# A change to a kernel

A Trainium2 kernel in Tile. Each change is traced through the code before it is run; then its result is given, and at the end why.

## The inputs

From the reference program:

~~~python
D_MODEL = 1024
BATCH = 1
SEQ = 512
DEPTH = 2
GRID_W = 64
CTX_LEN = 256
N_BRANCH = 4
BRANCH_W = 512
RW_HEADS = 8
RW_HEAD = 64
RW_C = RW_HEADS * RW_HEAD
RW_DECAY_LORA = 64
RW_ICLR_LORA = 64
RW_GN_EPS = 64e-5
RW_SHIFT_W = 3 * RW_C + RW_DECAY_LORA + RW_ICLR_LORA
CONV_CH = 512
CONV_K = 31
CONV_LN_EPS = 1e-5
WA_HEADS = 8
WA_KV_HEADS = 2
WA_HEAD = 64
WA_GROUP = WA_HEADS // WA_KV_HEADS
WINDOW = 128
BLOCK = 128
WA_SCALE = WA_HEAD ** -0.5
MLA_HEADS = 8
MLA_Q_RANK = 256
MLA_KV_RANK = 128
MLA_NOPE = 64
MLA_ROPE = 32
MLA_V = 64
MLA_SCALE = (MLA_NOPE + MLA_ROPE) ** -0.5
ROPE_BASE = 10000.0
NORM_EPS = 1e-6
IN_SPLITS = (
    ("rw", RW_SHIFT_W),
    ("cv_glu", 2 * CONV_CH),
    ("wa_q", WA_HEADS * WA_HEAD),
    ("wa_k", WA_KV_HEADS * WA_HEAD),
    ("wa_v", WA_KV_HEADS * WA_HEAD),
    ("mla_dq", MLA_Q_RANK),
    ("mla_dkv", MLA_KV_RANK),
    ("mla_kr", MLA_ROPE),
    ("z", N_BRANCH * BRANCH_W),
    ("gate", N_BRANCH * D_MODEL),
)
~~~

The reference program's inputs, by name, type and shape:

~~~text
x: float32 [1, 512, 1024]
c: float32 [1, 1024]
ctx: float32 [1, 256, 1024]
c_ctx: float32 [1024]
norm_w: float32 [2, 1024]
ada_w: float32 [2, 1024, 3072]
ada_b: float32 [2, 3072]
w_in: float32 [2, 1024, 10016]
rwkv_mu: float32 [2, 1664]
rwkv_w0: float32 [2, 2, 512]
rwkv_w_up: float32 [2, 2, 64, 512]
rwkv_a0: float32 [2, 2, 512]
rwkv_a_up: float32 [2, 2, 64, 512]
rwkv_k_k: float32 [2, 512]
rwkv_k_a: float32 [2, 512]
rwkv_r_k: float32 [2, 8, 64]
rwkv_gn_w: float32 [2, 512]
rwkv_gn_b: float32 [2, 512]
conv_w: float32 [2, 31, 512]
conv_b: float32 [2, 512]
conv_ln_w: float32 [2, 512]
conv_ln_b: float32 [2, 512]
attn_sink: float32 [2, 8]
mla_q_norm: float32 [2, 256]
mla_q_up: float32 [2, 256, 768]
mla_kv_norm: float32 [2, 128]
mla_kv_up: float32 [2, 128, 1024]
w_branch: float32 [2, 4, 512, 1024]
w_out: float32 [2, 1024, 1024]
final_norm_w: float32 [1024]
~~~

## The kernel

This version passes the check below. Parts that the changes do not touch are left out, as marked.

~~~python
import math
from contextlib import ExitStack
import numpy as np
import concourse.bass as bass
import concourse.tile as tile
from concourse import mybir
F32 = mybir.dt.float32
F32R = mybir.dt.float32r
BF16 = mybir.dt.bfloat16
AF = mybir.ActivationFunctionType
ALU = mybir.AluOpType
AX = mybir.AxisListType
PSUM = bass.MemoryType.PSUM
DRAM = bass.MemoryType.DRAM
D = 1024
KT = 8
TC, TX = 256, 512
TT_ = TC + TX
NL = 2
SEG_C, SEG_X = (0, TC), (TC, TT_)
C0 = math.exp(-0.5)
NCH = TT_ // 64
NCC = TC // 64
GT, GC, NG = 256, 4, 3
HALVES = [32 * h + 16 * m + j for m in range(2) for h in range(2) for j in range(16)]
TILES = {}
def _tile_columns():
    cols = []
    def add(name, lst):
        TILES[name] = len(cols)
        cols.append(list(lst) + [-1] * (128 - len(lst)))
# ... lines 32 to 63 left out
def branch_rows(b, i):
    if b == 2:
        return list(range(64 * i, 64 * i + 64)) + list(range(64 * (4 + i), 64 * (4 + i) + 64))
    return list(range(128 * i, 128 * i + 128))
COLS = _tile_columns()
NT = len(COLS)
PAR = {}
def _par_layout():
    off = 0
    for name, n in (("nw", 8), ("adab", 24), ("mu", 13), ("w0", 8), ("a0", 8), ("kk", 4), ("ka", 4),
                    ("rk", 4), ("gnw", 4), ("gnb", 4), ("cb", 4), ("clw", 4), ("clb", 4), ("qn", 2),
                    ("kvn", 1), ("sink", 8), ("cw", 124), ("fnw", 8)):
        PAR[name] = (off, n)
        off += n
    return off
NPAR = _par_layout()
CST = {}
def _constants():
# ... lines 82 to 84 left out
    def add(name, a):
        nonlocal off
        CST[name] = (off, a.shape[1])
        parts.append(a.astype(f))
        off += a.shape[1]
# ... lines 90 to 93 left out
    add("mask", np.tile(np.concatenate([strict, incl], 1), (2, 1)))
    add("blk", np.kron(np.eye(2), np.ones((64, 64))))
    add("ones", np.ones((128, 128)))
    add("scan", np.tile((np.arange(GT) % 64 != 0).astype(f)[None], (128, 1)))
    add("sel", (np.arange(128)[:, None] % 32 == np.arange(2)[None, :]).astype(f))
    return np.concatenate(parts, 1)
CONST = _constants()
NCONST = CONST.shape[1]
def _rope_tables():
# ... lines 103 to 105 left out
    def tab(q4):
        freqs = (np.float32(10000.0) ** (-np.arange(q4, dtype=f) / f(q4))).astype(f)
        cos, sin = np.zeros((4 * q4, TX), f), np.zeros((4 * q4, TX), f)
        for h in range(2):
            ang = pos[h][None, :] * freqs[:, None]
            for m in range(2):
                rows = slice(2 * q4 * h + q4 * m, 2 * q4 * h + q4 * (m + 1))
                cos[rows] = np.cos(ang)
                sin[rows] = np.sin(ang) * (-1 if m == 0 else 1)
        return cos, sin
# ... lines 116 to 121 left out
    return np.concatenate([np.tile(c, (2, 1)), np.tile(s, (2, 1)), m, lo, hi], 1).astype(f)
ROPE = _rope_tables()
def pack(inp):
    f = np.float32
    A = {k: np.asarray(v) for k, v in inp.items()}
# ... lines 127 to 143 left out
    out["w_up"] = np.tile(up.reshape(NL, 4, 64, 512), (1, 1, 2, 1))
# ... lines 145 to 150 left out
    def put(name, a):
        o, n = PAR[name]
        par[:, :, o:o + n] = a.reshape(NL, n, 128).transpose(0, 2, 1)
# ... lines 154 to 168 left out
class Net:
    def __init__(self, es, tc, a, out, taps=None):
        self.es, self.tc, self.nc, self.a, self.out = es, tc, tc.nc, a, out
        self.taps = taps or {}
        self.uid = 0
        nc = self.nc
        self.cp = es.enter_context(tc.tile_pool(name="const", bufs=1))
        self.hp = es.enter_context(tc.tile_pool(name="hx", bufs=KT))
        self.wp = es.enter_context(tc.tile_pool(name="w", bufs=2))
        self.ps = es.enter_context(tc.tile_pool(name="ps", bufs=1, space=PSUM))
        self.dr = es.enter_context(tc.tile_pool(name="dr", bufs=1, space=DRAM))
        self.cst = self.cp.tile([128, NCONST], F32, name="cst")
        nc.sync.dma_start(self.cst, a["cst"])
    def n(self, s):
        self.uid += 1
        return f"{s}_{self.uid}"
    def c(self, name):
        o, n = CST[name]
        return self.cst[:, o:o + n]
    def pm(self, name, i=0, n=1):
        o, _ = PAR[name]
        return self.par[:, o + i:o + i + n]
    def pd(self, n=512):
        return self.ps.tile([128, n], F32, tag="d", name=self.n("d"), bufs=2)
    def pD(self, n):
        return self.psum("D", [128, 512], 4)[:, :n]
    def psum(self, tag, shape, bufs):
        return self.pp.tile(shape, F32, tag=tag, name=self.n(tag), bufs=bufs)
    def pA(self, shape):
        return self.psum("A", shape, 3)
    def pB(self, shape):
        return self.psum("B", shape, 1)
    def pE(self, shape):
        return self.psum("E", shape, 1)
    def pS(self):
        return self.psum("S", [128, 1024], 2)
    def pT(self, shape):
        return self.psum("T", shape, 1)
    def tap(self, name, ap):
        if name in self.taps:
            self.nc.sync.dma_start(self.taps[name], ap)
    def split_w(self, src, n=1024, pool=None, bufs=3, raws=None):
# ... lines 211 to 213 left out
        for o in range(0, n, 512):
            raw = (raws or self.wp).tile([128, 512], F32, tag="raw", name=self.n("raw"), bufs=3)
            hi = pool.tile([128, 512], F32R, tag="wh", name=self.n("wh"), bufs=bufs)
            lo = pool.tile([128, 512], F32R, tag="wl", name=self.n("wl"), bufs=bufs)
# ... lines 218 to 223 left out
    def mm3(self, ps, wh, wl, xh, xl, first, last):
        mm = self.nc.tensor.matmul
        mm(ps, lhsT=wh, rhs=xh, start=first, stop=False)
        mm(ps, lhsT=wh, rhs=xl, start=False, stop=False)
        mm(ps, lhsT=wl, rhs=xh, start=False, stop=last)
    def dense(self, w, xs, segs, psum=None):
        outs = []
        nk = len(xs)
        for s0, s1 in segs:
            ps = (psum or self.pd)(s1 - s0)
            outs.append(ps)
            for h, (wh, wl) in enumerate(w):
                for i in range(4):
                    k, c = 4 * h + i, slice(128 * i, 128 * i + 128)
                    self.mm3(ps, wh[:, c], wl[:, c], xs[k][0][:, s0:s1], xs[k][1][:, s0:s1], k == 0, k == nk - 1)
        return outs
    def proj(self, l, name, segs):
        if (name, segs) in self.begun:
            return self.begun.pop((name, segs))
        return self.dense(self.split_w(self.a["w_in"][l, TILES[name]]), self.hx, segs)
    def begin(self, l, pool):
        names = ("wa", "k0", "v0")
        self.urgent = BP[l]
        ws = [self.split_w(self.a["w_in"][l, TILES[nm]], pool=pool, bufs=6, raws=pool if l else None) for nm in names]
        self.urgent = 0
        for seg in (SEG_C, SEG_X):
            for nm, w in zip(names, ws):
                psum = None if seg == SEG_X and nm != "wa" else self.pD
                self.begun[nm, (seg,)] = self.dense(w, self.hx, (seg,), psum)
    def silu_c(self, xp):
        nc, cp = self.nc, self.cp
        cT = xp.tile([128, 16], F32, name="cT")
        nc.sync.dma_start(cT, self.a["cT"])
        th = xp.tile([128, 16], F32, name="cth")
        nc.scalar.activation(th, cT, AF.Tanh, scale=0.5)
        nc.vector.tensor_scalar(out=th, in0=th, scalar1=0.5, scalar2=0.5, op0=ALU.mult, op1=ALU.add)
        self.sc = cp.tile([128, KT, 32], F32, name="silc")
        nc.vector.memset(self.sc, 0.0)
        nc.vector.tensor_tensor(out=self.sc[:, :, 0:2], in0=cT.rearrange("p (k j) -> p k j", j=2),
                                in1=th.rearrange("p (k j) -> p k j", j=2), op=ALU.mult)
    def ada(self, pool, bufs, psum, l, fts, mod, par):
        nc = self.nc
        m = min(2, len(fts))
        for g in range(0, len(fts), m):
            bank = psum([128, 130 * m])
            ps, pm = bank[:, :128 * m], bank[:, 128 * m:]
            for x, ft in enumerate(fts[g:g + m]):
                for h in range(2):
                    raw = pool.tile([128, 512], F32, tag="araw", name=self.n("ada"), bufs=bufs)
# ... lines 273 to 276 left out
            s = pool.tile([128, 128 * m], F32, tag="adas", name=self.n("adas"), bufs=min(bufs, 2))
# ... lines 278 to 284 left out
    def ada_later(self, pool, mods):
# ... lines 286 to 288 left out
        def load(i):
            raws.append(pool.tile([128, 512], F32, tag="araw", name=self.n("ada"), bufs=ARAW))
            nc.sync.dma_start(raws[-1], self.a["ada_slim"][i])
# ... lines 292 to 294 left out
        for g in range(0, len(fts), 2):
            s = pool.tile([128, 256], F32, tag="adas", name=self.n("adas"), bufs=1)
# ... lines 297 to 315 left out
    def layer_params(self, l):
        nc, cp = self.nc, self.cp
        par = cp.tile([128, NPAR], F32, tag="par", name=f"par{l}", bufs=2)
        nc.sync.dma_start(par, self.a["par"][l])
        mod = cp.tile([128, 24, 2], F32, tag="mod", name=f"mod{l}", bufs=2)
        return par, mod
    def derived(self):
        nc = self.nc
        d = self.cp.tile([128, 64], F32, tag="dpar", name=self.n("dpar"), bufs=1)
# ... lines 325 to 334 left out
    def rstd(self, out, ps, scale, eps):
        nc = self.nc
        nc.vector.tensor_scalar(out=out, in0=ps, scalar1=scale, scalar2=eps, op0=ALU.mult, op1=ALU.add)
        nc.scalar.activation(out, out, AF.Sqrt)
        for i in range(0, out.shape[-1], 128):
            nc.vector.reciprocal(out[:, i:i + 128], out[:, i:i + 128])
    def norm_mod(self, pool, j, xt, sums):
        nc = self.nc
        if j == 0:
            self.modA = self.cp.tile([128, KT, 2], F32, tag="modA", name=self.n("modA"), bufs=1)
            self.hx = [(self.hp.tile([128, TT_], F32R, tag="hxh", name=self.n("hxh")),
                        self.hp.tile([128, TT_], F32R, tag="hxl", name=self.n("hxl"))) for k in range(KT)]
        A = self.modA
        s0, s1 = (SEG_C, SEG_X)[j]
        n = s1 - s0
        rs = pool.tile([128, n], F32, tag=f"rs{j}", name=self.n("rs"), bufs=1)
        self.rstd(rs, sums, 1.0 / D, 1e-6)
        for k in range(KT):
# ... lines 353 to 358 left out
            t = pool.tile([128, n], F32, tag=f"hxt{j}", name=self.n("hxt"), bufs=3)
# ... lines 360 to 362 left out
            nc.vector.scalar_tensor_tensor(out=lo[:, s0:s1], in0=t, scalar=sh,
                                           in1=hi[:, s0:s1].bitcast(F32), op0=ALU.add, op1=ALU.subtract)
    def shift_mix(self, rp, ps, m, o):
        nc = self.nc
        n = o.shape[-1]
        f = rp.tile([128, TX + 2], F32, tag="f", name=self.n("f"), bufs=FB)
        nc.gpsimd.memset(f[:, 0:n + 2:n + 1], 0.0)
        nc.scalar.copy(f[:, 1:1 + n], ps)
        nc.vector.tensor_tensor(out=o, in0=f[:, 0:n], in1=f[:, 2:2 + n], op=ALU.add)
        nc.scalar.activation(f[:, 1:1 + n], f[:, 1:1 + n], AF.Identity, scale=self.dp["mu1"][:, m:m + 1])
        nc.vector.scalar_tensor_tensor(out=o, in0=o, scalar=self.dp["muh"][:, m:m + 1],
                                       in1=f[:, 1:1 + n], op0=ALU.mult, op1=ALU.add)
    def rwkv(self, l, rp):
# ... lines 376 to 378 left out
        both = (SEG_C, SEG_X)
        early = (("f", TX + 2, FB), ("stg", TX, STG), ("cu", TX + 30, 1), ("cacc", TX, 1))
        for tag, n, bufs in (("KB", 1024, 4), ("KR", 1024, 4), ("v2", 512, 4), ("KBt", 512, 2), ("VU", 512, 2),
                             ("X0", 256, 2), ("Xc", 128, 2), ("M", 128, 3), ("MD", 128, 2), ("o0", 256, 1),
                             ("o1", 512, 1), ("gsq", 256, 1), ("gb", 256, 1)) + (early if l else ()) + (("G", 1024, 7),):
            rp.tile([128, n], F32, tag=tag, name=self.n(tag), bufs=bufs)
        self.TM = rp.tile([128, 2 * NCH, 64], F32, tag="TM", name=self.n("TM"), bufs=1)
        right = ExitStack()
        self.rq = rq = right.enter_context(self.tc.tile_pool(name=f"q{l}", bufs=1, side="right", reuse_waits="tile"))
        for tag, n, bufs in (("wup", 512, 1), ("wul", 256, 1), ("r", GT, RB), ("tmp", GT, 4), ("kk", GT, 1),
                             ("th", GT, 1), ("kd", GT, 2), ("big", 1024, 3)):
            rq.tile([128, n], F32, tag=tag, name=self.n(tag), bufs=bufs)
        wa = self.dr.tile([2, 128, TT_], F32, name=self.n("wa"))
        self.rkv = {}
        def lora(segs):
            for ps, (s0, s1) in zip(self.proj(l, "wa", segs), segs):
                both = rp.tile([128, 2, TX], F32, tag="KB", name=self.n("wab"), bufs=4)
                x, hi = both[:, 0, :s1 - s0], both[:, 1, :s1 - s0]
                self.shift_mix(rp, ps, 12, x)
                nc.scalar.activation(x[0:64], x[0:64], AF.Tanh)
                nc.scalar.copy(hi.bitcast(F32R), x)
                nc.vector.tensor_tensor(out=x.bitcast(F32R), in0=x, in1=hi, op=ALU.subtract)
                nc.scalar.dma_start(wa[0, 0:64, s0:s1], hi[0:64])
                nc.scalar.dma_start(wa[0, 64:128, s0:s1], x[0:64])
                nc.scalar.dma_start(wa[1, 0:64, s0:s1], x[64:128])
                nc.scalar.dma_start(wa[1, 64:128, s0:s1], hi[64:128])
        units = self.side_units(l, rp)
        def fill(n):
            for _ in range(min(n, len(units))):
                units.pop(0)()
        for segs in ((SEG_C,), (SEG_X,)):
            lora(segs)
            self.rwkv_proj(l, rp, 0, "kv", segs)
        if not self.last:
            self.rwkv_proj(l, rp, 0, "r", both)
# ... lines 414 to 423 left out
        for p in range(4):
# ... lines 425 to 443 left out
            self.rwkv_post(rp, p, st)
            if p == 3:
                self.window_rope()
            if p < 2:
# ... lines 448 to 451 left out
    def rwkv_proj(self, l, rp, p, names="kvr", segs=(SEG_C, SEG_X)):
        nc = self.nc
        for nm in names:
            sg = (SEG_X,) if self.last and nm == "r" else segs
            if (nm, p) not in self.rkv:
                self.rkv[nm, p] = self.dr.tile([128, TT_], F32, tag=f"{nm}mix", name=self.n(f"{nm}mix"), bufs=4)
            for ps, (s0, s1) in zip(self.proj(l, f"{nm}{p}", sg), sg):
                t = self.stage(rp, s1 - s0)
                self.shift_mix(rp, ps, 4 * "rkv".index(nm) + p, t)
                nc.sync.dma_start(self.rkv[nm, p][:, s0:s1], t)
    def stage(self, rp, n):
        return rp.tile([128, TX], F32, tag="stg", name=self.n("stg"), bufs=STG)[:, :n]
    def rwkv_state(self, l, rp, p):
        nc = self.nc
        st = {"p": p, "KB": {}, "KR": {}, "v2": {}, "M": None, "o": {}, "c": None}
        st["wup"] = self.rq.tile([128, 2, 2, 128], F32R, tag="wup", name=self.n("wup"), bufs=1)
        st["wul"] = self.rq.tile([128, 2, 128], F32R, tag="wul", name=self.n("wul"), bufs=1)
        for x in range(2):
            raw = self.rq.tile([128, 256], F32, tag="tmp", name=self.n("wraw"), bufs=4)
            hi, rows = st["wup"][:, x].rearrange("p d c -> p (d c)"), slice(64 * x, 64 * x + 64)
            nc.sync.dma_start(raw, self.a["w_up"][l, p][:, 256 * x:256 * x + 256])
            nc.scalar.copy(hi, raw)
            nc.vector.tensor_tensor(out=st["wul"][rows].rearrange("p d c -> p (d c)"), in0=raw[rows],
                                    in1=hi[rows].bitcast(F32), op=ALU.subtract)
        st["Dl"] = rp.tile([128, 2, NCH], F32, tag="Dl", name=self.n("Dl"), bufs=2)
        st["bon"] = self.dr.tile([128, TT_], F32, tag="bon", name=self.n("bon"), bufs=2)
        return st
    def rwkv_prep(self, rp, g, wa, st):
# ... lines 480 to 484 left out
        for x in ((0,) if g == 0 else (1, 2) if g == 1 else ()):
            st["KB"][x] = rp.tile([128, 2, GC, 2, 64], F32, tag="KB", name=self.n("KB"), bufs=4)
            st["KR"][x] = rp.tile([128, GC, 2, 2, 64], F32, tag="KR", name=self.n("KR"), bufs=4)
            st["v2"][x] = rp.tile([128, GC, 2, 64], F32, tag="v2", name=self.n("v2"), bufs=4)
        dest = (g, (0, 2, 1)[g])
        ch = lambda ap: ap.rearrange("p (c t) -> p c t", t=64)
        T = lambda nm, tag="tmp", bufs=4: self.rq.tile([128, GT], F32, tag=tag, name=self.n(nm), bufs=bufs)
        V, S, P = nc.vector, nc.scalar, nc.gpsimd
# ... lines 493 to 495 left out
        big = self.rq.tile([128, 4, GT], F32, tag="big", name=self.n("kvx"), bufs=3)
# ... lines 497 to 502 left out
        def lora(ps, x, d):
            rows = slice(64 * x, 64 * x + 64)
            nc.tensor.matmul(ps, lhsT=st["wup"][:, x, d], rhs=xl[:, x].bitcast(F32R), start=True, stop=False)
            nc.tensor.matmul(ps, lhsT=st["wul"][rows, d], rhs=xl[rows, x].bitcast(F32R), start=False, stop=True)
        nc.gpsimd.tensor_copy(st["v2"][dest[0]][:, :, 1, :], ch(v))
        S.copy(st["v2"][dest[1]][:, :, 0, :], ch(v)[:, ::-1, ::-1])
        sq = T("sq")
        S.activation(sq, k, AF.Square, scale=col("kk", p))
        ps = self.pE([128, n])
        nc.tensor.matmul(ps, lhsT=self.c("blk"), rhs=sq, start=True, stop=True)
        kk = T("kk", "kk", 1)
        V.tensor_scalar(out=kk, in0=ps, scalar1=1e-24, scalar2=None, op0=ALU.max)
        V.reciprocal(kk, kk)
        V.scalar_tensor_tensor(out=kk, in0=k, scalar=col("kk", p), in1=kk, op0=ALU.mult, op1=ALU.mult)
        kds = []
        for d in range(2):
# ... lines 519 to 535 left out
            L = T("L")
            V.tensor_tensor_scan(out=L, data0=self.c("scan"), data1=lw, initial=0.0, op0=ALU.mult, op1=ALU.add)
            E = self.rq.tile([128, GC, 65], F32, tag="E", name=self.n("E"), bufs=1)
# ... lines 539 to 559 left out
    def rwkv_gram(self, rp, st):
# ... lines 561 to 563 left out
        for c in range(0, NCH, 2):
            x, cl = c // GC, c % GC
            KB, KR = st["KB"][x], st["KR"][x]
            w = 64 if (self.last and x == 0) else 128
            G = rp.tile([128, 2, 2, 2, 128], F32, tag="G", name=self.n("G"), bufs=NCH // 2 + 1)
# ... lines 569 to 582 left out
    def rwkv_inverse(self, rp, st):
        nc = self.nc
        V, S, P = nc.vector, nc.scalar, nc.gpsimd
        Gs = st["G"]
        nb = 2 * NCH
        T = lambda nm: self.rq.tile([128, 32, 32], F32, tag="big", name=self.n(nm), bufs=3)
        AT, B, X = T("AT"), T("B"), T("X")
# ... lines 590 to 597 left out
        V.transpose(out=flat(B), in_=flat(AT))
        P.memset(X, 0.0)
        P.memset(flat(X)[:, ::33], 1.0)
        tmp = self.rq.tile([128, 256], F32, tag="Xt", name=self.n("Xt"), bufs=1)
# ... lines 602 to 607 left out
        U, TA = T("U"), T("TA")
        V.transpose(out=TA.rearrange("p q s -> p s q"), in_=X)
        V.transpose(out=U.rearrange("p q t -> p t q"), in_=X.rearrange("p s t -> p t s"))
        return U, TA
    def rwkv_factors(self, st, U, TA):
        nc = self.nc
        S, P = nc.scalar, nc.gpsimd
        TM, nb = self.TM, 2 * NCH
        Y = self.rq.tile([128, 32, 32], F32, tag="big", name=self.n("Y"), bufs=3)
# ... lines 617 to 644 left out
    def rwkv_chunk(self, rp, st, c):
        cur = st["c"] or self.chunk_front(rp, st, c)
        st["c"] = self.chunk_front(rp, st, c + 2) if c + 2 < NCH else None
        self.chunk_back(rp, st, c, *cur)
    def chunk_front(self, rp, st, c):
        nc = self.nc
        V, S, mm = nc.vector, nc.scalar, nc.tensor.matmul
        half = (slice(0, 64), slice(64, 128))
        ident = self.c("ident")
        g, cl = c // GC, c % GC
        KB, v2, G = st["KB"][g], st["v2"][g], st["G"][c // 2]
        T = lambda nm, shape, bufs=2: rp.tile(shape, F32, tag=nm, name=self.n(nm), bufs=bufs)
# ... lines 657 to 665 left out
        VU = T("VU", [128, 2, 2, 2, 64])
# ... lines 667 to 678 left out
    def chunk_back(self, rp, st, c, KBt, VU, X0):
        nc, tc = self.nc, self.tc
        V, S, P, mm = nc.vector, nc.scalar, nc.gpsimd, nc.tensor.matmul
# ... lines 682 to 684 left out
        T = lambda nm, shape, bufs=2: rp.tile(shape, F32, tag=nm, name=self.n(nm), bufs=bufs)
        read = not (self.last and g == 0)
        Ms = []
        for i in range(2):
            M = st["M"]
            Ms.append(M)
            D = Dl[:, :, c + i:c + i + 1]
# ... lines 692 to 694 left out
            X = X0[:, i]
            if M is not None:
# ... lines 697 to 699 left out
                X = T("Xc", [128, 2, 64])
# ... lines 701 to 716 left out
            MD = T("MD", [128, 2, 64])
# ... lines 718 to 736 left out
        if c == e0:
            st["o"][sg] = rp.tile([128, 64 * (e1 - e0)], F32, tag=f"o{sg}", name=self.n("o"), bufs=1)
# ... lines 739 to 747 left out
    def rwkv_post(self, rp, p, st):
        nc = self.nc
        V, S = nc.vector, nc.scalar
        for g in range(1 if self.last else 0, NG):
            n = GT
            s0, s1 = GT * g, GT * g + GT
            b = 0 if g == 0 else s0 - TC
            x = st["o"][min(g, 1)][:, b:b + n]
            bv = rp.tile([128, n], F32, tag="gb", name=self.n("bl"), bufs=1)
            nc.sync.dma_start(bv, st["bon"][:, s0:s1])
            ps = self.pE([128, n])
            nc.tensor.matmul(ps, lhsT=self.c("blk"), rhs=x, start=True, stop=True)
            V.scalar_tensor_tensor(out=x, in0=ps, scalar=-1.0 / 64, in1=x, op0=ALU.mult, op1=ALU.add)
            sq = rp.tile([128, n], F32, tag="gsq", name=self.n("gsq"), bufs=1)
            S.activation(sq, x, AF.Square)
            ps = self.pE([128, n])
            nc.tensor.matmul(ps, lhsT=self.c("blk"), rhs=sq, start=True, stop=True)
            V.tensor_scalar(out=sq, in0=ps, scalar1=1.0 / 64, scalar2=64e-5, op0=ALU.mult, op1=ALU.add)
            S.activation(sq, sq, AF.Sqrt)
            V.reciprocal(sq, sq)
            V.tensor_tensor(out=x, in0=x, in1=sq, op=ALU.mult)
            S.activation(x, x, AF.Identity, bias=self.pm("gnb", p), scale=self.pm("gnw", p))
            V.tensor_tensor(out=x, in0=x, in1=bv, op=ALU.add)
            nc.sync.dma_start(self.y[0][:, p, s0:s1], x)
    def side_units(self, l, rp):
        nc = self.nc
        V, S = nc.vector, nc.scalar
        both = (SEG_C, SEG_X)
        full = both if l < NL - 1 else (SEG_X,)
        self.sp, self.cv = {}, self.dr.tile([128, 4, TT_], F32, name=self.n("cv"))
        def store(name, t, s0, s1):
            if name not in self.sp:
                self.sp[name] = self.dr.tile([128, TT_], F32, tag="sp" + name, name=self.n("sp" + name), bufs=1)
            nc.sync.dma_start(self.sp[name][:, s0:s1], t)
        def plain(name, segs):
            for ps, (s0, s1) in zip(self.proj(l, name, segs), segs):
                t = self.stage(rp, s1 - s0)
                S.copy(t, ps)
                store(name, t, s0, s1)
        def glu(i):
            ts = []
            for ps, (s0, s1) in zip(self.proj(l, f"gb{i}", full), full):
                ts.append(self.stage(rp, s1 - s0))
                S.activation(ts[-1], ps, AF.Tanh, scale=0.5)
            for t, ps, (s0, s1) in zip(ts, self.proj(l, f"ga{i}", full), full):
                V.scalar_tensor_tensor(out=t, in0=t, scalar=1.0, in1=ps, op0=ALU.add, op1=ALU.mult)
                store(f"u{i}", t, s0, s1)
            self.conv_taps(l, rp, i)
        def gate(b, i):
            for ps, (s0, s1) in zip(self.proj(l, f"z{b}{i}", full), full):
                t = self.stage(rp, s1 - s0)
                S.activation(t, ps, AF.Tanh, scale=0.5)
                V.scalar_tensor_tensor(out=t, in0=t, scalar=1.0, in1=ps, op0=ALU.add, op1=ALU.mult)
                store(f"z{b}{i}", t, s0, s1)
        def mix(b, f):
            for ps, (s0, s1) in zip(self.proj(l, f"g{b}{f}", full), full):
                t = self.stage(rp, s1 - s0)
                S.activation(t, ps, AF.Tanh, scale=0.5)
                store(f"g{b}{f}", t, s0, s1)
        units = [lambda i=i: glu(i) for i in range(4)]
        units += [lambda a=a: plain(*a) for a in (("ak", both), ("av", both), ("q0", full), ("q1", full), ("q2", full),
                                                  ("q3", full), ("dkv", both), ("kr", both), ("dq0", full), ("dq1", full))]
        units += [lambda b=b, i=i: gate(b, i) for b in range(4) for i in range(4)]
        units += [lambda f=f: mix(*f) for f in AHEAD[l]]
        return units
    def conv_taps(self, l, rp, i):
        nc, tc = self.nc, self.tc
        V, S = nc.vector, nc.scalar
        with tc.high_priority(-1000000):
            for s0, s1 in (SEG_C, SEG_X) if l < NL - 1 else (SEG_X,):
                n = s1 - s0
                u = rp.tile([128, TX + 30], F32, tag="cu", name=self.n("cu"), bufs=1)
# ... lines 820 to 822 left out
                acc = rp.tile([128, TX], F32, tag="cacc", name=self.n("cacc"), bufs=1)[:, :n]
# ... lines 824 to 831 left out
    def conv_norm(self, l, cp):
        nc = self.nc
        V, S, P_ = nc.vector, nc.scalar, nc.gpsimd
        wide = lambda ap: ap.unsqueeze(1).to_broadcast([128, 4, CN])
        for s0 in range(TC if l == NL - 1 else 0, TT_, CN)[::-1]:
            x = cp.tile([128, 4, CN], F32, tag="cx", name=self.n("cx"), bufs=1)
            t = cp.tile([128, 4, CN], F32, tag="ctmp", name=self.n("ctmp"), bufs=1)
            r = t[:, 2]
            def total(a):
                nc.vector.tensor_tensor(out=t[:, 0:2], in0=a[:, 0:2], in1=a[:, 2:4], op=ALU.add)
                nc.vector.tensor_tensor(out=r, in0=t[:, 0], in1=t[:, 1], op=ALU.add)
            nc.sync.dma_start(x, self.cv[:, :, s0:s0 + CN])
            total(x)
            yield
            ps = self.pT([128, CN])
            nc.tensor.matmul(ps, lhsT=self.c("ones"), rhs=r, start=True, stop=True)
            V.scalar_tensor_tensor(out=x, in0=wide(ps), scalar=-1.0 / 512, in1=x, op0=ALU.mult, op1=ALU.add)
            S.activation(t, x, AF.Square)
            total(t)
            yield
            ps = self.pT([128, CN])
            nc.tensor.matmul(ps, lhsT=self.c("ones"), rhs=r, start=True, stop=True)
            self.rstd(r, ps, 1.0 / 512, 4e-5)
            V.tensor_tensor(out=x, in0=x, in1=wide(r), op=ALU.mult)
            for i in range(4):
                S.activation(x[:, i], x[:, i], AF.Identity, bias=self.dp["clbh"][:, i:i + 1], scale=self.dp["clwh"][:, i:i + 1])
            S.activation(t, x, AF.Tanh)
            V.scalar_tensor_tensor(out=x, in0=t, scalar=1.0, in1=x, op0=ALU.add, op1=ALU.mult)
            nc.sync.dma_start(self.y[1][:, :, s0:s0 + CN], x)
            yield
    def softmax(self, ap, rows, scale, sink=None):
        nc = self.nc
        V, S = nc.vector, nc.scalar
        n = len(rows)
        st = ap.tile([128, 6, 4], F32, tag="st", name=self.n("st"), bufs=3)
# ... lines 867 to 883 left out
    def pt_copy(self, out, in_):
        self.alt = getattr(self, "alt", 0) + 1
        if self.alt % 2:
            self.nc.scalar.copy(out, in_)
        else:
            self.nc.vector.tensor_copy(out, in_)
    def window_inputs(self, l):
        nc = self.nc
        self.wr = ExitStack()
        self.wq = ap = self.wr.enter_context(self.tc.tile_pool(name=f"wq{l}", bufs=1, side="right", reuse_waits="tile"))
        self.rt = ap.tile([128, 2 * TX + 256], F32, tag="rope", name=self.n("rope"), bufs=1)
        nc.sync.dma_start(self.rt[:, :2 * TX], self.a["rope"][:, :2 * TX])
        nc.sync.dma_start(self.rt[:, 2 * TX:], self.a["rope"][:, 3 * TX:])
        self.ak = ap.tile([128, TT_], F32, tag="ak", name=self.n("ak"), bufs=1)
        nc.sync.dma_start(self.ak, self.sp["ak"])
        self.aq = self.window_queries(TC, TT_)
        self.av = ap.tile([128, TT_], F32, tag="av", name=self.n("av"), bufs=1)
        nc.sync.dma_start(self.av, self.sp["av"])
        wide = ap.tile([128, 2 * TT_], F32, tag="akh", name=self.n("qr"), bufs=1)
        self.partners = [self.rotated("ak")] + [self.rotated(f"q{i}", wide[:, TX * i:TX * i + TX]) for i in range(3)]
    def rotated(self, name, t=None):
        if t is None:
            t = self.wq.tile([128, TX], F32, tag="rtmp", name=self.n("rtmp"), bufs=1)
        for r in range(0, 128, 32):
            self.nc.sync.dma_start(t[r:r + 32], self.sp[name][r ^ 32:(r ^ 32) + 32, TC:])
        return t
    def window_queries(self, s0, s1):
        q = self.wq.tile([128, 4, TX], F32, tag="aq", name=self.n("aq"), bufs=1)[:, :, :s1 - s0]
        for i in range(4):
            self.nc.sync.dma_start(q[:, i], self.sp[f"q{i}"][:, s0:s1])
        return q
    def window_rope(self):
        nc = self.nc
        rt = self.rt
        cos, sin = rt[:, 0:TX], rt[:, TX:2 * TX]
        self.mk = mk = self.wq.tile([128, 3, 128], BF16, tag="wmask", name=self.n("wmask"), bufs=1)
        nc.vector.tensor_copy(mk[:, 0:2], rt[:, 2 * TX:].rearrange("p (a b) -> p a b", a=2))
        nc.vector.tensor_copy(mk[:, 2], self.c("ident"))
        for i, x in enumerate([self.ak[:, TC:]] + [self.aq[:, j] for j in range(4)]):
            t = self.partners[i] if i < 4 else self.rotated("q3")
            nc.vector.tensor_tensor(out=t, in0=t, in1=sin, op=ALU.mult)
            nc.vector.tensor_tensor(out=x, in0=x, in1=cos, op=ALU.mult)
            nc.gpsimd.tensor_tensor(out=x, in0=x, in1=t, op=ALU.add)
            if i == 3:
                self.window_keys()
    def window_keys(self):
        nc, k = self.nc, self.ak
        self.kh = self.wq.tile([128, 2, TT_], F32R, tag="akh", name=self.n("akh"), bufs=1)
        for kv in range(2):
            rows = slice(64 * kv, 64 * kv + 64)
            for half in (rows, slice(64 - 64 * kv, 128 - 64 * kv)):
                nc.scalar.copy(self.kh[half, kv], k[rows])
    def window(self, l, ap, nxt):
        nc = self.nc
        V, S, P_ = nc.vector, nc.scalar, nc.gpsimd
        both = (SEG_C, SEG_X)
        full = both if l < NL - 1 else (SEG_X,)
        ident = self.c("ident")
        k, v, mk = self.ak, self.av, self.mk
        sk8 = self.cp.tile([128, 8], F32, tag="sk8", name=self.n("sk8"), bufs=1)
        V.tensor_scalar(out=sk8, in0=self.pm("sink", 0, 8), scalar1=8.0, scalar2=None, op0=ALU.mult)
        vt = ap.tile([128, 6, 128], F32, tag="avt", name=self.n("avt"), bufs=1)
        for g in (0, 3):
            ps = self.pT([128, 3, 128])
            for b in range(3):
                nc.tensor.transpose(ps[:, b], v[:, 128 * (g + b):128 * (g + b) + 128], ident)
            S.copy(vt[:, g:g + 3], ps)
        kl = self.wq.tile([128, TT_], F32R, tag="av", name=self.n("akl"), bufs=1)
        for kv in range(2):
            rows = slice(64 * kv, 64 * kv + 64)
            V.tensor_tensor(out=kl[rows], in0=k[rows], in1=self.kh[rows, kv].bitcast(F32), op=ALU.subtract)
# ... lines 955 to 958 left out
        def stack(q, kv):
            t = ap.tile([128, 512], F32R, tag="aqs", name=self.n("aqs"), bufs=2)
            rows, other = slice(64 * kv, 64 * kv + 64), slice(64 - 64 * kv, 128 - 64 * kv)
            tv = t.rearrange("p (i t) -> p i t", i=4)
            S.copy(tv[rows], q[rows])
            V.tensor_tensor(out=tv[other], in0=q[rows], in1=tv[rows].bitcast(F32), op=ALU.subtract)
            return t
        def scores(q, kv, b, lo, hi, nb, lat):
            ps = self.pS()
            rows = slice(64 * kv, 64 * kv + 64)
            parts = [(TC, 0, TC)] + ([(512, TC + 128 * lo, 128 * (hi - lo))] if lat else [])
            with self.tc.manual_schedule(engines={mybir.EngineType.PE}):
                for o, c, n in parts:
                    nc.tensor.matmul(ps[:, o:o + n], lhsT=q, rhs=self.kh[:, kv, c:c + n], start=True, stop=False)
                    nc.tensor.matmul(ps[:, o:o + n], lhsT=q[rows], rhs=kl[rows, c:c + n], start=False,
                                     stop=o < 512)
                if lat:
                    edges = ([(b - 1 - lo, 0)] if b > 0 else []) + ([(b + 1 - lo, 1)] if b < nb - 1 else [])
                    for o, w in edges:
                        nc.tensor.matmul(ps[:, 512 + 128 * o:512 + 128 * o + 128], lhsT=mk[:, 2], rhs=mk[:, w],
                                         start=False, stop=(o, w) == edges[-1])
            return ps[:, 512 - TC:512 + 128 * (hi - lo)]
        def readout(Ps, kblocks, kv, acc, dst):
            rows = slice(64 * kv, 64 * kv + 64)
            for x, kb in enumerate(kblocks):
                pt = self.pT([128, 4, 128])
                for i in range(4):
                    nc.tensor.transpose(pt[:, i], Ps[i][:, 128 * x:128 * x + 128], ident)
                PT = ap.tile([128, 512], F32, tag="aPT", name=self.n("aPT"), bufs=2)
                self.pt_copy(PT, pt.rearrange("p a b -> p (a b)"))
                nc.tensor.matmul(acc[rows].rearrange("p a b -> p (a b)"), lhsT=vt[:, kb, rows], rhs=PT,
                                 start=x == 0, stop=x == len(kblocks) - 1)
                for _ in range(ASTEP):
                    next(ada, None)
            if kv:
                st = ap.tile([128, 4, 128], F32, tag="aO", name=self.n("aO"), bufs=1)
                S.copy(st, acc)
                nc.sync.dma_start(dst, st)
        for seg in full[::-1]:
# ... lines 998 to 1001 left out
            for b in range(nb):
# ... lines 1003 to 1005 left out
                for kv in range(2):
                    Ps = [ap.tile([128, 640], F32, tag="aP", name=self.n("aP"), bufs=8)[:, :128 * len(kblocks)]
                          for i in range(4)]
                    qt = stack(qs[:, :, 128 * b:128 * b + 128], kv)
                    self.softmax(ap, [(lambda i=i: scores(qt[:, 128 * i:128 * i + 128], kv, b, lo, hi, nb, lat),
                                       Ps[i]) for i in range(4)], WA_SCALE,
                                 (self.pm("sink", 4 * kv, 4), sk8[:, 4 * kv:4 * kv + 4]))
                    units += 1
                    if units >= CONV_AT:
                        next(conv, None)
                    if pending:
                        readout(*pending.pop())
                    acc = self.pE([128, 4, 128]) if kv == 0 else acc
                    pending.append((Ps, kblocks, kv, acc, self.y[2][:, :, s0 + 128 * b:s0 + 128 * b + 128]))
        readout(*pending.pop())
        for rest in (conv, ada):
            for _ in rest:
                pass
    def hilo(self, pool, src, tag, rows=128, bufs=1):
        n = src.shape[-1]
        hi = pool.tile([128, n], F32R, tag=tag + "h", name=self.n(tag + "h"), bufs=bufs)
        lo = pool.tile([128, n], F32R, tag=tag + "l", name=self.n(tag + "l"), bufs=bufs)
        self.nc.scalar.copy(hi[:rows], src)
        self.nc.vector.tensor_tensor(out=lo[:rows], in0=src, in1=hi[:rows].bitcast(F32), op=ALU.subtract)
        return hi, lo
    def mla(self, l, ap):
        nc = self.nc
        V, S, P_ = nc.vector, nc.scalar, nc.gpsimd
        both = (SEG_C, SEG_X)
        full = both if l < NL - 1 else (SEG_X,)
        ident = self.c("ident")
        rp = ap.tile([128, TX], F32, tag="rope", name=self.n("ropem"), bufs=1)
        nc.sync.dma_start(rp, self.a["rope"][:, 2 * TX:3 * TX])
        def load(name, s0, s1, tag):
            t = ap.tile([128, s1 - s0], F32, tag=tag, name=self.n(name), bufs=1)
            nc.sync.dma_start(t, self.sp[name][:, s0:s1])
            return t
        def weights(src, tag):
            w = ap.tile([128, src.shape[-1]], F32, tag="mPT", name=self.n("mw"), bufs=2)
            nc.sync.dma_start(w, src)
            return self.hilo(ap, w, tag)
        def normed(xs, par):
            n = xs[0].shape[-1]
            r = ap.tile([128, n], F32, tag="mO", name=self.n("mrs"), bufs=1)
            ps = self.pS()[:, :n]
            for i, x in enumerate(xs):
                sq = ap.tile([128, n], F32, tag="mtmp", name=self.n("msq"), bufs=1) if i else r
# ... lines 1053 to 1062 left out
        ck = ap.tile([128, TT_], F32, tag="ck", name=self.n("ck"), bufs=1)
        ckh = ap.tile([128, TT_], F32R, tag="mKh", name=self.n("ckh"), bufs=1)
        ckl = ap.tile([128, TT_], F32R, tag="mKl", name=self.n("ckl"), bufs=1)
# ... lines 1066 to 1071 left out
        vt = ap.tile([128, 6, 512], F32, tag="mvt", name=self.n("mvt"), bufs=1)
# ... lines 1073 to 1078 left out
        Kh = ap.tile([128, TT_], F32R, tag="mKh", name=self.n("mKh"), bufs=1)
        Kl = ap.tile([128, TT_], F32R, tag="mKl", name=self.n("mKl"), bufs=1)
        rr = slice(64, 96)
        kr = load("kr", TC, TT_, "mqh")
        t = ap.tile([128, TX], F32, tag="mtmp", name=self.n("mt"), bufs=1)
        V.tensor_tensor(out=t[rr], in0=kr[96:128], in1=rp[96:128], op=ALU.mult)
        V.tensor_tensor(out=kr[rr], in0=kr[rr], in1=rp[rr], op=ALU.mult)
        V.tensor_tensor(out=kr[rr], in0=kr[rr], in1=t[rr], op=ALU.add)
        S.copy(Kh[rr, TC:], kr[rr])
        V.tensor_tensor(out=Kl[rr, TC:], in0=kr[rr], in1=Kh[rr, TC:].bitcast(F32), op=ALU.subtract)
        kc = load("kr", 0, TC, "mqh")
        S.copy(Kh[rr, :TC], kc[rr])
        V.tensor_tensor(out=Kl[rr, :TC], in0=kc[rr], in1=Kh[rr, :TC].bitcast(F32), op=ALU.subtract)
        pending = []
        def readout(Ps, h, nb, nk, s0, s1):
# ... lines 1094 to 1096 left out
            for kb in range(nk):
# ... lines 1098 to 1100 left out
                PT = ap.tile([128, n], F32, tag="mPT", name=self.n("mPT"), bufs=2)
# ... lines 1102 to 1104 left out
            st = ap.tile([128, n], F32, tag="mO", name=self.n("mO"), bufs=1)
            S.copy(st[rows], acc[rows])
            nc.sync.dma_start(self.y[3][rows, h // 2, s0:s1], st[rows])
        for s0, s1 in full[::-1]:
# ... lines 1109 to 1115 left out
            for hp in range(4):
                qw = weights(self.a["q_up"][l][:, 512 * hp:512 * hp + 512], "mw")
                ku = ap.tile([128, 128], F32, tag="mku", name=self.n("mku"), bufs=2)
                nc.sync.dma_start(ku, self.a["kv_up"][l][:, 128 * hp:128 * hp + 128])
                for hh in range(2):
# ... lines 1121 to 1133 left out
                    qf = ap.tile([128, n], F32, tag="mtmp", name=self.n("mqf"), bufs=1)
# ... lines 1135 to 1142 left out
                    def scores(b):
                        bs = slice(128 * b, 128 * b + 128)
                        ps = self.pS()
                        for k0 in range(0, t1, 512):
                            k1 = min(k0 + 512, t1)
                            self.mm3(ps[:, k0:k1], qh[0:96, bs], ql[0:96, bs], Kh[0:96, k0:k1], Kl[0:96, k0:k1], True, True)
                        return ps[:, :t1]
                    Ps = []
                    for b in range(nb):
                        P = ap.tile([128, TT_], F32, tag="mP", name=self.n("mP"), bufs=MP)[:, :t1]
# ... lines 1153 to 1158 left out
    def merge(self, l, mp, gp, order, nmp, nxt):
        nc = self.nc
        V, S, P_ = nc.vector, nc.scalar, nc.gpsimd
# ... lines 1162 to 1165 left out
        ep = es.enter_context(self.tc.tile_pool(name=f"e{l}", bufs=1, reuse_waits="tile"))
        for n, b in enumerate(order):
            up, nb = ((gp, 1), (ep, 2))[n // 3]
            us = []
            for i in range(4):
                y = up.tile([128, TT_], F32, tag="yl", name=self.n("yl"), bufs=nb)
                nc.sync.dma_start(y[:, t0:t1], self.y[b][:, i, t0:t1])
                zt = up.tile([128, TT_], F32, tag="zt", name=self.n("zt"), bufs=nb)
                nc.sync.dma_start(zt[:, t0:t1], self.sp[f"z{b}{i}"][:, t0:t1])
                V.tensor_tensor(out=zt[:, t0:t1], in0=zt[:, t0:t1], in1=y[:, t0:t1], op=ALU.mult)
                uh = up.tile([128, TT_], F32R, tag="uh", name=self.n("uh"), bufs=4)
                ul = up.tile([128, TT_], F32R, tag="ul", name=self.n("ul"), bufs=4)
# ... lines 1178 to 1180 left out
            for f in range(8):
                th = gp.tile([128, TT_], F32, tag="gt", name=self.n("gt"), bufs=2)
# ... lines 1183 to 1189 left out
                if first:
                    m[f] = mp.tile([128, TT_], F32, tag="m", name=self.n("m"), bufs=8)
# ... lines 1192 to 1200 left out
        op = es.enter_context(self.tc.tile_pool(name=f"o{l}", bufs=1, reuse_waits="tile"))
        if not last:
            self.pp = nmp.enter_context(self.tc.tile_pool(name=f"ps0{l + 1}", bufs=1, space=PSUM, reuse_waits="tile"))
            self.np = nmp.enter_context(self.tc.tile_pool(name=f"nm{l + 1}", bufs=1, side="right", reuse_waits="tile"))
            for tag in ("wh", "wl"):
                self.np.tile([128, 512], F32R, tag=tag, name=self.n(tag), bufs=6)
        ms = []
        for f in range(8):
            pool, th, tl, nb = (self.hp, "hxh", "hxl", None) if last else (gp, "uh", "ul", 4) if f < 4 else (op, "mh", "ml", 4)
            hi = pool.tile([128, TT_], F32R, tag=th, name=self.n("mh"), bufs=nb)
            lo = pool.tile([128, TT_], F32R, tag=tl, name=self.n("ml"), bufs=nb)
# ... lines 1212 to 1214 left out
        g = self.cp.tile([128, 8, 2], F32, tag="g4", name=self.n("g4"), bufs=1)
        V.tensor_scalar(out=g, in0=self.mod[:, 16:24, :], scalar1=0.25, scalar2=None, op0=ALU.mult)
# ... lines 1217 to 1220 left out
        acc = gp.tile([128, TT_], F32, tag="zt", name=self.n("sqs"), bufs=1)
        sums = {h: self.pr.tile([128, h[1] - h[0]], F32, tag=f"R{i}", name=self.n("R"), bufs=1)
                for i, h in enumerate(parts)}
        for f, sg in steps:
            u0, u1 = sg[0][0], sg[-1][1]
            x = op.tile([128, TT_], F32, tag="xr", name=self.n("xr"), bufs=2)
            nc.sync.dma_start(x[:, u0:u1], self.x_res[f][:, u0:u1])
            if xn[f] is None:
                xn[f] = mp.tile([128, TT_], F32, tag="m", name=self.n("xn"), bufs=8)
# ... lines 1230 to 1239 left out
            sq = acc if f == 0 else gp.tile([128, TT_], F32, tag="gt", name=self.n("sq"), bufs=2)
# ... lines 1241 to 1254 left out
    def final_norm(self, pool, xn, ps, s0, s1):
        nc = self.nc
        n = s1 - s0
        y = pool.tile([128, KT, n], F32, tag="fy", name=self.n("fy"), bufs=2)
        for k in range(KT):
            nc.scalar.activation(y[:, k], xn[k][:, s0:s1], AF.Identity, scale=self.pm("fnw", k))
        rs = pool.tile([128, n], F32, tag="frs", name=self.n("frs"), bufs=2)
# ... lines 1262 to 1268 left out
    def run(self):
        nc, tc, a = self.nc, self.tc, self.a
        self.low_engine = nc.gpsimd
        self.y = [self.dr.tile([128, 4, TT_], F32, name=f"y{b}") for b in range(4)]
        xt, held = [], ExitStack()
        xp = held.enter_context(tc.tile_pool(name="x0", bufs=1))
        self.silu_c(xp)
        for k in range(KT):
            t = xp.tile([128, TT_], F32, name=f"x{k}")
# ... lines 1278 to 1284 left out
        pp = held.enter_context(tc.tile_pool(name="ps0", bufs=1, space=PSUM, reuse_waits="tile"))
# ... lines 1286 to 1289 left out
        acc = xp.tile([128, TT_], F32, name="sqs")
        nc.scalar.activation(acc, xt[0], AF.Square)
        for k in range(1, KT):
            sq = xp.tile([128, TT_], F32, tag="sq", name=self.n("sq"), bufs=2)
# ... lines 1294 to 1296 left out
        for ps, (s0, s1) in zip(sums, (SEG_C, SEG_X)):
# ... lines 1298 to 1300 left out
        pool = nmp.enter_context(tc.tile_pool(name="nm0", bufs=1, reuse_waits="tile"))
        for j in range(2):
            self.norm_mod(pool, j, xt, sums[j])
        for l in range(NL):
# ... lines 1305 to 1308 left out
            with tc.tile_pool(name=f"p1{l}", bufs=4, reuse_waits="tile") as rp, \
                    tc.tile_pool(name=f"ps1{l}", bufs=1, space=PSUM, reuse_waits="tile") as self.pp:
# ... lines 1311 to 1314 left out
            mp = held.enter_context(tc.tile_pool(name=f"m{l}", bufs=1, reuse_waits="tile"))
            with tc.tile_pool(name=f"g{l}", bufs=1, reuse_waits="tile") as gp:
                self.gp = gp
                with tc.tile_pool(name=f"ps2{l}", bufs=1, space=PSUM, reuse_waits="tile") as self.pp:
                    with tc.tile_pool(name=f"w{l}", bufs=1, reuse_waits="tile") as ap:
                        self.window(l, ap, nxt)
                    self.wr.close()
                    with tc.tile_pool(name=f"l{l}", bufs=1, reuse_waits="tile") as ap:
# ... lines 1323 to 1325 left out
                self.pr = held.enter_context(tc.tile_pool(name=f"psr{l}", bufs=1, space=PSUM, reuse_waits="tile"))
                xt = self.merge(l, mp, gp, (0, 1, 2, 3), nmp, nxt)
                pool = self.np
            if l < NL - 1:
                x1 = self.dr.tile([KT, 128, TT_], F32, name="x1")
# ... lines 1331 to 1334 left out
CONV_AT = 3
CN = 256
MP = 7
BP = (1, 0)
WARM = 8
ARAW = 2
ASTEP = 1
PRIO = (0, 1000000)
FB, STG = 2, 2
RB = 1
FILL = (3, 3, 5, 7, 10)
AHEAD = tuple([(2, 7 - i) for i in range(n)] for n in (2, 8))
WA_SCALE = 64 ** -0.5
MLA_SCALE = 96 ** -0.5
def kernel(**inputs):
# ... lines 1350 to 1353 left out
    aps = {k: nc.dram_tensor(f"in_{k}", v.shape, mybir.dt.from_np(v.dtype), kind="ExternalInput").ap()
           for k, v in arrays.items()}
    out = nc.dram_tensor("out_y", (KT, 128, TX), F32, kind="ExternalOutput").ap()
# ... lines 1357 to 1362 left out
~~~

## The check

Each version is built for the chip and then run in the instruction-level simulator with its race detector on. The run must end, and the outputs must be finite and agree with the reference within bounds. A version can fail by a data race, a semaphore race, a deadlock, NaN or inf, wrong values, a read of memory that it has not written, or a refusal by the build. The simulator fills memory that was never written with NaN and refuses most reads of bytes that still belong to an earlier tile. Tile gives a tile its slot at its first write; tiles of one tag take their slots in the order in which the code first writes them, while other ready work may be reordered; a deadlock over slots is found when the kernel is built. The race detector takes semaphore waits and drains, with what follows from them, as order. Queue order serves between TensorE's matmuls and transposes, except in the row-tile case below; on another engine it does not order a compute instruction's write after an earlier compute instruction's read, whatever the distance. It also counts as data races, when nothing orders them, two engines on one PSUM bank and 32-partition quadrant, reads included; two matmuls from different row tiles of one tiling mode into one bank and quadrant; and two Pool instructions in which different Q7 cores both read or both write the same 16 partitions, the cores being counted from each operand's start partition. A wait on an engine's compute instruction covers its earlier compute instructions. Most reads of SBUF or PSUM bytes last written under another tensor's name are refused, padding included.

## Change 1, to the kernel above

~~~diff
--- before.py
+++ after.py
@@ -441,9 +441,12 @@
             if p == 2:
                 right.close()
                 self.window_inputs(l)
+            if p == 3:
+                self.window_values()
             self.rwkv_post(rp, p, st)
             if p == 3:
                 self.window_rope()
+                self.window_low()
             if p < 2:
                 self.rwkv_proj(l, rp, p + 2)
             fill(FILL[p + 1])
@@ -933,25 +936,30 @@
             rows = slice(64 * kv, 64 * kv + 64)
             for half in (rows, slice(64 - 64 * kv, 128 - 64 * kv)):
                 nc.scalar.copy(self.kh[half, kv], k[rows])
+    def window_values(self):
+        nc = self.nc
+        self.vt = self.wq.tile([128, 6, 128], F32, tag="avt", name=self.n("avt"), bufs=1)
+        for g in (0, 3):
+            ps = self.pA([128, 3, 128])
+            for b in range(3):
+                nc.tensor.transpose(ps[:, b], self.av[:, 128 * (g + b):128 * (g + b) + 128], self.c("ident"))
+            nc.scalar.copy(self.vt[:, g:g + 3], ps)
+    def window_low(self):
+        self.kl = self.wq.tile([128, TT_], F32R, tag="av", name=self.n("akl"), bufs=1)
+        for kv in range(2):
+            rows = slice(64 * kv, 64 * kv + 64)
+            self.nc.vector.tensor_tensor(out=self.kl[rows], in0=self.ak[rows], in1=self.kh[rows, kv].bitcast(F32),
+                                         op=ALU.subtract)
     def window(self, l, ap, nxt):
         nc = self.nc
         V, S, P_ = nc.vector, nc.scalar, nc.gpsimd
         both = (SEG_C, SEG_X)
         full = both if l < NL - 1 else (SEG_X,)
         ident = self.c("ident")
-        k, v, mk = self.ak, self.av, self.mk
+        mk = self.mk
         sk8 = self.cp.tile([128, 8], F32, tag="sk8", name=self.n("sk8"), bufs=1)
         V.tensor_scalar(out=sk8, in0=self.pm("sink", 0, 8), scalar1=8.0, scalar2=None, op0=ALU.mult)
-        vt = ap.tile([128, 6, 128], F32, tag="avt", name=self.n("avt"), bufs=1)
-        for g in (0, 3):
-            ps = self.pT([128, 3, 128])
-            for b in range(3):
-                nc.tensor.transpose(ps[:, b], v[:, 128 * (g + b):128 * (g + b) + 128], ident)
-            S.copy(vt[:, g:g + 3], ps)
-        kl = self.wq.tile([128, TT_], F32R, tag="av", name=self.n("akl"), bufs=1)
-        for kv in range(2):
-            rows = slice(64 * kv, 64 * kv + 64)
-            V.tensor_tensor(out=kl[rows], in0=k[rows], in1=self.kh[rows, kv].bitcast(F32), op=ALU.subtract)
+        vt, kl = self.vt, self.kl
         pending = []
         units = 0
         conv = self.conv_norm(l, ap)
~~~

### Trace

Step 1. The diff, hunk by hunk.
- `rwkv`, p == 3: `self.window_values()` is called before `rwkv_post`, and `self.window_low()` after `window_rope()`.
- `window_values`: new tag `avt` in the pool `wq` (side right), [128, 6, 128] F32, bufs 1. It uses two `pA` PSUM tiles [128, 3, 128], six transposes and two ScalarE copies.
- `window_low`: `akl` in tag `av` of `wq`, with two VectorE subtracts from `self.ak` and `self.kh`.
- `window`: the same work is removed, together with its `avt` in the pool `ap` and two `pT` tiles. The locals `k` and `v` go; `vt, kl = self.vt, self.kl`.

Step 2. Who writes `av` before the transposes? `self.av` is created in `window_inputs`, at p == 2, by `nc.sync.dma_start(self.av, self.sp["av"])` over all 768 columns. `window_values` runs one trip later. g = 0 reads columns 0 to 383 and g = 3 reads 384 to 767, so every column read has been written. Tile tracks the DMA as the writer and puts the wait on the first transpose. This closes.

Step 3. PSUM. `ps[:, b]` is 128 F32 columns, and three of them take 1536 bytes, inside one 2 KiB bank. `pA` has bufs 3 and `self.pp` is `ps1{l}` at this point, where the old code used `ps2{l}`. Each transpose has full 128-row operands, so no row tiles mix. Two `pA` tiles are written and each is released by its `nc.scalar.copy`. Nothing holds an `A` slot while waiting for these copies in the printed lines; the uses of `A` in `chunk_front` and `chunk_back` are left out. ScalarE may read PSUM and write SBUF. The copies fill `vt[:, 0:3]` and `vt[:, 3:6]`, all six blocks that `readout` indexes through `vt[:, kb, rows]`.

Step 4. Can `akl` wait on itself through tag `av`? With bufs 1, its first write needs the release of `self.av`, whose readers are the six transposes. Those are now issued before `rwkv_post(p = 3)`, ahead of `window_low`. No reader of `self.av` in the printed lines comes after `akl`; the lines left out of `window` would need the removed local `v`. There is no slot cycle here.

Step 5. Are `ak` and `kh` final when `window_low` reads them? `window_rope` runs i = 0 first: `x = self.ak[:, TC:]` gets two VectorE products and the gpsimd add. At i = 3, `window_keys` copies `k[rows]` into `self.kh[half, kv]`. For kv = 0 the halves are rows 0-63 and 64-127, both taken from k rows 0-63. For kv = 1 both halves take k rows 64-127. `window_low` follows the whole loop, so for kv = 0 rows 0-63 of `kh[:, 0]` are written and for kv = 1 rows 64-127 of `kh[:, 1]`. Both operands and the output start in the same quadrant (0 or 64), so the Vector hazard over two SBUF inputs in different quadrants is absent. The result is the same rounding remainder as before, and the output is F32R, as it was before. Values are unchanged.

Step 6. Lifetime: `self.wr.close()` comes after `self.window(l, ap, nxt)`, so `vt` and `kl` live through every readout. The next layer makes new ones in `wq{l}`. Lines 955 to 958 follow the removed block; the hunk shows them as `pending`, `units`, `conv` and one more line, which is left out.

Step 7. Space. Is there room for 3072 more bytes per partition in `wq` while `p1{l}` is still open? Before the change `avt` lay in `ap`, which opens after `p1{l}` closes. Now it is beside the whole of `rp`. The sum must be formed in bytes, with tiles padded to 32 bytes.

Step 8. Standing pools.
- `const`: `cst` needs at least ident 128, mask 128, blk 128, ones 128, scan 256, sel 2 = 770 columns, 3080 → 3104. `par` has 236 columns, 944 → 960, twice = 1920. `mod` 192 × 2 = 384, `silc` 1024, `dpar` 256, `modA` 64, `sk8` 32, `g4` 64. Total 6848. The width of `ident` is in a line left out, but it is the identity of 128-partition transposes.
- `hx`: 16 tiles of 3072 = 49152.
- `w`: raw, wh, wl, three of 2048 each = 18432.
Together 74432.

Step 9. `rp`: KB 16384, KR 16384, v2 8192, KBt 4096, VU 4096, X0 2048, Xc 1024, M 1536, MD 1024, o0 1024, o1 2048, gsq 1024, gb 1024 make 59904. f is 514 × 4 = 2056 → 2080, twice 4160; stg 4096; cu 2168 → 2176; cacc 2048; G 7 × 4096 = 28672; TM 24 × 64 × 4 = 6144; Dl 96 × 2 = 192. Total 107392. In layer 0 the `early` tags are not pre-declared, yet `stage`, `shift_mix` and `conv_taps` take them from the same `rp`.

Step 10. `wq` before the change: rope 1280 × 4 = 5120, ak 3072, aq 8192, av 3072, akh 6144, rtmp 2048, wmask 768 = 28416. With `avt`, 31488. `rq` has been closed by `right.close()` before `wq` opens, so it does not add. Its own printed tags (24576, plus E 1056 and Xt 1024) are smaller than `wq`, so `wq` sets this peak.

Step 11. Before: 74432 + 107392 + 28416 = 210240. The Trainium skill's SBUF page gives 224 KiB active less 16 KiB of DMA scratch, about 208 KiB, or 212992 bytes. The old version fits with 2752 to spare. After: 213312, which is 320 bytes over. Dropping the padding saves only 112 bytes (24 + 32 + 48 + 8); the sum would still be 213200. Leaving out `sk8` and `g4` would still give 213216.

Step 12. Could any term not be live? `rp` is held by the `with` around `p1{l}` for the whole of `rwkv`; nothing printed closes part of it. `const`, `hx` and `w` are entered on `es`. The `wq` tags are all first written while `rp` is open: `wmask` in `window_rope` at p == 3, `rtmp` in `rotated`. Tiles that the lines left out might add only enlarge the sum. The doubt is how the allocator counts and the exact usable figure, since the excess is small.

Step 13. Weighing. The data flow closes: values, order, the `av` slot, PSUM and quadrants. What remains is the new 3072-byte tag placed next to the full `rwkv` working set, where about 2.7 KiB was left. That would be met at build time, before any instruction runs. The forecast is a refusal for lack of SBUF space, with a pass as the alternative if the allocator has a few hundred bytes more than the sum shows.

Verdict before the run: the build refuses it (chance of passing: 27 in 100).

### Result

The version was refused by the build.

~~~text
ValueError: Not enough space for pool "wq0" with 30.75 kb per partition, max_allocated=0 in MemoryType.SB. There was 30.28125 kb per partition left
  Pool allocated at kernel.py:896
  line 1365, in kernel: with tile.TileContext(nc) as tc, ExitStack() as es:
~~~

## Trying a fix

Steps 7 to 11 found this: pool "wq0" asks 30.75 kb, the 31488 bytes of step 10, against 30.28125 kb left, 480 bytes short. `avt` can do without a tag of its own; `rope`, 5120 bytes, is free for its 3072 once `window_rope` ends.

~~~diff
--- before.py
+++ after.py
@@ -442,9 +442,8 @@
                 right.close()
                 self.window_inputs(l)
-            if p == 3:
-                self.window_values()
             self.rwkv_post(rp, p, st)
             if p == 3:
                 self.window_rope()
+                self.window_values()
                 self.window_low()
             if p < 2:
@@ -939,5 +938,5 @@
     def window_values(self):
         nc = self.nc
-        self.vt = self.wq.tile([128, 6, 128], F32, tag="avt", name=self.n("avt"), bufs=1)
+        self.vt = self.wq.tile([128, 6, 128], F32, tag="rope", name=self.n("avt"), bufs=1)
         for g in (0, 3):
             ps = self.pA([128, 3, 128])
~~~

Both `wq` pools return to 28416 bytes, the size that passed. The first copy into `vt` waits for the mask copy and rotary products that read `self.rt`; none of these needs `vt`. The transposes still precede `akl`, so tag `av` closes. Two `A` tiles may wait for that release, within three buffers. A left-out later reader of `self.rt` could break this, but the masks are already in `self.mk`, so a pass is likely. Chance of passing: 88 in 100.

The patched version passed the check.

The run confirms that the pools fit and that the shared slot passes the build and the race detector; the patched version was not run on a chip. The patch cures the fault for the check by removing the extra space demand. It keeps the work in `rwkv`, but `window_values`, which change 1 called before `rwkv_post`, now follows `window_rope`, and the `vt` copies wait for the readers of `self.rt`. That no left-out line reads `self.rt` later was a guess before the run.

## Why change 1 failed

The rule that decides comes from the build: a pool's padded tags must fit in the bytes left beside the pools still open. A tag of its own adds to that sum; a shared one costs only the larger tile.

Before the change `vt` came from `ap`, which opens after `rp` has closed, so it never stood beside the rwkv working set.

On a chip. The build refuses this version, so no program exists and nothing reaches a chip.

The trace in hindsight. The forecast was right. Steps 7 and 10 decided it: the new tag stands beside the whole of `rp`, and the pool has the size that step 10 gives.

Step 11 is false in "320 bytes over" and "2752 to spare". The message's figures give 480 over and 2592 spare. Step 13's "about 2.7 KiB was left" repeats this; 2592 bytes is about 2.5 KiB. The trace's standing sum of 181824 is 160 below what 212992 less 31008 implies. Whether those 160 bytes are left-out tiles or a usable total below 212992 cannot be told from what is printed; step 8 took the width of `ident` from a left-out line.

The result settles step 13's doubt about a few hundred spare bytes: the pool does not fit. The message does not print the usable total, so that part of step 12's doubt stays open.

To carry over. When a tile moves from a late pool to one open beside a large working set, add up that pool's padded tags against the bytes left there; where a one-buffer slot is shared with a short-lived tile, none of that tile's readers may need the new tile.
